# A change to a kernel

A Trainium2 kernel in raw Bass. Each change is traced through the code before it is run; then its result is given, and at the end why.

## The inputs

From the reference program:

~~~python
D_MODEL = 1024
BATCH = 1
SEQ = 512
DEPTH = 2
N_MIXERS = 2
SB_HEADS = 16
SB_HEAD_DIM = D_MODEL // SB_HEADS
Q_BLOCK = 128
HG_EXPAND = 128
HG_HEADS = D_MODEL // HG_EXPAND
HG_KEY_DIM = HG_EXPAND
HG_VAL_DIM = D_MODEL // HG_HEADS
HG_CHUNK = 64
D_FF = 4 * D_MODEL
N_SB = (DEPTH + N_MIXERS - 1) // N_MIXERS
N_HG = DEPTH // N_MIXERS
EPS = 1e-6
CHUNK = 64
CONV_K = 4
GLA_HEADS = 4
GLA_DK = 64
GLA_DV = 128
GLA_QK = GLA_HEADS * GLA_DK
GLA_WIDTH = GLA_HEADS * GLA_DV
GLA_GATE_RANK = 16
GLA_GATE_TEMP = 16.0
DIFF_HEADS = 4
DIFF_DH = 64
DIFF_DV = 2 * DIFF_DH
DIFF_QK = DIFF_HEADS * 2 * DIFF_DH
DIFF_WIDTH = DIFF_HEADS * DIFF_DV
MIX_WIDTH = GLA_WIDTH + DIFF_WIDTH
GLA_CONV_WIDTH = 2 * GLA_QK + GLA_WIDTH
SPLIT_SIZES = (GLA_QK, GLA_QK, GLA_WIDTH, GLA_GATE_RANK, GLA_WIDTH,
               DIFF_QK, DIFF_QK, DIFF_WIDTH, DIFF_WIDTH)
IN_WIDTH = 2 * GLA_QK + 2 * GLA_WIDTH + GLA_GATE_RANK + 2 * DIFF_QK + 2 * DIFF_WIDTH
_drawn_inputs = setup_inputs
def setup_inputs(seed=0):
    out = dict(first_inputs(seed))
    for name, value in second_inputs(seed + 1).items():
        if name != "x":
            out[name + "_2"] = value
    return out
def setup_inputs(seed=0):
    import zlib
    import numpy as np
    out = dict(_drawn_inputs(seed))
    spreads = {}
    factors = {'norm_gains': 2.988,
     'sb_q_gain': 8.0,
     'sb_k_gain': 8.0,
     'hg_norm_gain': 8.0,
     'b_ada_2': 3.701,
     'norm_g_2': 8.0,
     'w_gk_2': 3.286,
     'b_gk_2': 8.0,
     'gla_norm_g_2': 8.0,
     'qn_g_2': 8.0,
     'kn_g_2': 8.0,
     'lam_q1_2': 8.0,
     'lam_k1_2': 8.0,
     'lam_q2_2': 6.952,
     'lam_k2_2': 8.0,
     'diff_norm_g_2': 8.0}
    for name, (base, spread) in spreads.items():
        noise = np.random.default_rng([zlib.crc32(name.encode()), seed]).standard_normal(out[name].shape)
        drawn = base * np.exp(spread * noise) if base else spread * noise
        out[name] = __import__('jax').numpy.asarray(drawn.astype(out[name].dtype))
    for name, factor in factors.items():
        out[name] = (out[name] * factor).astype(out[name].dtype)
    return out
~~~

## The kernel

This version passes the check below. Parts that the changes do not touch are left out, as marked.

~~~python
import math
from contextlib import ExitStack
import numpy as np
import concourse.bass as bass
from concourse import mybir
P = 128
SEQ = 512
D_MODEL = 1024
KT = D_MODEL // P
ST = SEQ // P
D_FF = 4 * D_MODEL
FH = D_FF // 2 // P
# ... lines 13 to 15 left out
DH = 64
PAIRS = D_MODEL // P
HG_HEADS = D_MODEL // P
CHUNK = 64
NCH = SEQ // CHUNK
DIFF_HEADS = 4
GLA_PAIRS = 2
# ... lines 23 to 32 left out
T_ATT_O = T_ATT + 3 * PAIRS
# ... lines 34 to 37 left out
T_B2 = T_MLP1 + 2 * (FH + 2 * KT)
B2_TILES = 1 + 6 * GLA_PAIRS + 4 * DIFF_HEADS + KT
T_END = T_B2 + 2 * B2_TILES
RAW = 4
# ... lines 42 to 50 left out
M_ONES, M_HEADS, M_ID, M_NEGTRI, M_NEGONE, M_MASK = range(6)
R_ID, R_NEGTRI, R_NEGONE, R_MASK = range(4)
# ... lines 53 to 57 left out
    for name, width in [("ng00", KT), ("ng01", KT), ("ng10", KT), ("ng11", KT), ("qg", 1), ("kg", 1), ("hgg", 1),
                        ("c", KT)]:
# ... lines 60 to 62 left out
        for name, width in [("norm_g", KT), ("b_ada", MOD_TILES), ("conv", 4 * KT), ("b_gk", 2), ("gla_g", 1),
                            ("qn", 1), ("kn", 1), ("diff_g", 1), ("lam", 4)]:
# ... lines 65 to 68 left out
class At:
    def __init__(self, rep, j=None, body=0):
        if isinstance(j, int):
            rep, j = rep + j * body, None
        self.rep, self.j, self.body = rep, j, body
    def __add__(self, k):
        return At(self.rep + k, self.j, self.body)
    def of(self, mul, add=0):
        v = self.rep * mul + add
        return v if self.j is None else self.j * (self.body * mul) + v
    @property
    def v(self):
        return self.of(1)
    def map(self, mul, add=0):
        return At(self.rep * mul + add, self.j, self.body * mul)
def build_program(nc, stream, ada_w, x_in, vecs_in, mats_in, lvmask_in, wgk_in, y_out, upto="all"):
    with ExitStack() as ctx:
# ... lines 86 to 111 left out
        scr2 = sb("scr2", [P, 16, SEQ], F32)
# ... lines 113 to 116 left out
        ps_g = [psum(f"ps_g{i}", [P, SEQ]) for i in range(2)]
        ps_z = [psum(f"ps_z{i}", [P, SEQ]) for i in range(3)]
# ... lines 119 to 126 left out
        tile_used = sem("tile_used")
        x_ready = sem("x_ready")
# ... lines 129 to 141 left out
        def ev(name):
            if name not in s:
                s[name] = sem(name)
            return s[name]
        def vec(name, k=0):
            return vecs[:, VC[name] + k:VC[name] + k + 1]
        def raw_slot(t):
            return t.rep % (RAW - 1) if t.rep < T_ATT_O else (t.rep - T_ATT_O) % RAW
        def raw_count(t):
            if t.rep < T_ATT_O:
                ring, before, n = RAW - 1, 0, t.rep
            else:
                ring, n = RAW, t.rep - T_ATT_O
                before = T_ATT_O // (RAW - 1) if raw_slot(t) < RAW - 1 else 0
            v = 16 * (before + n // ring + 1)
            return v if t.j is None else t.j * (16 * (t.body // ring)) + v
        def split_hi(act, t):
            act.wait_ge(raw_in[raw_slot(t)], raw_count(t))
            if t.rep >= 2:
                act.wait_ge(tile_used, t.of(1, -1))
            nc.scalar.activation(w_hi[:, t.rep % 2], raw[:, raw_slot(t)], ACT.Copy).then_inc(whi_ready, 1)
        def split_lo(pool, t):
            pool.wait_ge(whi_ready, t.of(1, 1))
            nc.gpsimd.tensor_tensor(w_lo[:, t.rep % 2], raw[:, raw_slot(t)], w_hi[:, t.rep % 2].bitcast(F32),
                                    ALU.subtract).then_inc(wlo_ready, 1)
        def gemm(pe, t, o, rhs, kts, first, last, waits=None, free=None):
            pe.wait_ge(wlo_ready, t.of(1, 1))
            if free:
                pe.wait_ge(*free)
            bank = ps_g[o % 2]
            for n, (k, kk) in enumerate(kts):
                if waits is not None:
                    waits(pe, k)
                hi, lo = rhs(k)
                for m, (w, r) in enumerate([(w_hi, hi), (w_hi, lo), (w_lo, hi)]):
                    ins = nc.tensor.matmul(bank[:], w[:, t.rep % 2, kk], r, start=(first and n == 0 and m == 0),
                                           stop=(last and n == len(kts) - 1 and m == 2))
            if kts[-1][1] == KT - 1:
                ins.then_inc(tile_used, 1)
        def h_rhs(k):
            return h_hi[:, k], h_lo[:, k]
        def a_rhs(k):
            return a_hi(k), a_lo(k)
        ALL = [(k, k) for k in range(KT)]
# ... lines 186 to 195 left out
        def norm_act(act, n, shift=None):
            act.wait_ge(nstat_ready, n + 1)
            act.activation(rstd_x, ps_s[:], ACT.Ln, bias=small[:, 0:1], scale=1.0 / D_MODEL).then_inc(nln_done, 1)
            act.wait_ge(nln_done, n + 1)
            act.activation(rstd_x, rstd_x, ACT.Exp, scale=-0.5).then_inc(nrstd_ready, 1)
            for k in range(KT):
                act.wait_ge(h_tmp, KT * n + k + 1)
                if shift is None:
                    act.activation(h_hi[:, k], tmp_x[k % 2], ACT.Copy).then_inc(hhi_ready, 1)
                else:
                    act.activation(h_hi[:, k], tmp_x[k % 2], ACT.Identity, bias=shift(k)).then_inc(hhi_ready, 1)
        def norm_dve(dve, n, gain, shift=None, tiles_before=0):
            dve.wait_ge(nrstd_ready, n + 1)
            nc.vector.memset(acc[:], 0.0).then_inc(acc_zero, 1)
            if tiles_before:
                dve.wait_ge(tile_used, tiles_before)
            for k in range(KT):
# ... lines 213 to 216 left out
                nc.vector.scalar_tensor_tensor(tmp_x[k % 2], x[:, k], gain(k), rstd_x, ALU.mult,
                                               ALU.mult).then_inc(h_tmp, 1)
# ... lines 219 to 221 left out
        def lo_part(dve, n, k, shift):
            dve.wait_ge(hhi_ready, KT * n + k + 1)
            hi = h_hi[:, k].bitcast(F32)
            if shift is None:
                nc.vector.tensor_tensor(h_lo[:, k], tmp_x[k % 2], hi, ALU.subtract).then_inc(h_ready, 1)
            else:
                nc.vector.scalar_tensor_tensor(h_lo[:, k], tmp_x[k % 2], shift(k), hi, ALU.add,
                                               ALU.subtract).then_inc(h_ready, 1)
# ... lines 230 to 238 stand in the diff
                nc.vector.scalar_tensor_tensor(xd, bank, gate(d), xd, ALU.mult, ALU.add).then_inc(x_ready, 1)
            if squares:
                sum_dve(dve, q)
        def sum_dve(dve, q):
            dve.wait_ge(xsq_ready, q.of(1, 1))
            dve.wait_ge(acc_ready, q.v)
            nc.vector.tensor_tensor(acc[:], acc[:], xsq[q.rep % 2], ALU.add).then_inc(acc_ready, 1)
        def square_act(act, d, r, q):
            act.wait_ge(x_ready, r.of(1, 1))
# ... lines 248 to 250 left out
        def prologue_act(act):
            c3 = small[:, 16:24]
            act.activation(c3, c3, ACT.Exp, scale=-1.0).then_inc(csil_act, 1)
            act.wait_ge(csil_act, 1)
            act.activation(c3, c3, ACT.Ln, bias=1.0).then_inc(csil_act, 1)
# ... lines 256 to 259 left out
        class Unit:
# ... lines 261 to 264 left out
            def act_square(self, act, n, src):
                if n.rep:
                    act.wait_ge(self.stat_ready, n.v)
                act.activation(self.sq, src, ACT.Square).then_inc(self.sq_ready, 1)
# ... lines 269 to 274 left out
            def act_rstd(self, act, n, used, k):
# ... lines 276 to 278 left out
                act.activation(self.rstd, ps_s[:], ACT.Ln, bias=small[:, 0:1],
                               scale=1.0 / self.width).then_inc(self.ln_done, 1)
                act.wait_ge(self.ln_done, n.of(1, 1))
                act.activation(self.rstd, self.rstd, ACT.Exp, scale=-0.5).then_inc(self.rstd_ready, 1)
        class Turn:
# ... lines 284 to 286 left out
            def pe(self, pe, n, src):
# ... lines 288 to 290 left out
                for i in range(ST):
                    ins = nc.tensor.transpose(ps_t[:, i * P:(i + 1) * P], src[:, i * P:(i + 1) * P],
# ... lines 293 to 297 left out
        class LogSig:
# ... lines 299 to 306 left out
            def act(self, act, n):
                act.wait_ge(self.abs_ready, n.of(1, 1))
                act.activation(self.buf, self.buf, ACT.Exp, scale=-1.0).then_inc(self.exp_done, 1)
                act.wait_ge(self.exp_done, n.of(1, 1))
                act.activation(self.buf, self.buf, ACT.Ln, bias=1.0).then_inc(self.ln_ready, 1)
            def dve_min(self, dve, n, src, dst):
                dve.wait_ge(self.ln_ready, n.of(1, 1))
                return nc.vector.scalar_tensor_tensor(dst, src, 0.0, self.buf, ALU.min,
                                                      ALU.subtract).then_inc(self.ready, 1)
# ... lines 316 to 332 left out
        def att_z(pe, a, h):
# ... lines 334 to 338 left out
            for i in (0, 1, 3, 2):
# ... lines 340 to 343 left out
                ins = nc.tensor.matmul(ps_z[c][:, col:col + P], mats_r[:, R_ID], mats_r[:, R_MASK], start=False,
# ... lines 345 to 347 left out
        def att_tri(pe, a, h):
            H = a.map(2, h)
            def add(i, j, last=False):
                (ci, coli), (cj, colj) = Z_AT[i], Z_AT[j]
                w, col = SEQ - P * j, coli + P * (j - i)
                for n, part in enumerate((sp_hi, sp_lo)):
                    ins = nc.tensor.matmul(ps_z[ci][:, col:col + w], mats_r[:, R_NEGTRI if i == j else R_NEGONE],
# ... lines 355 to 367 left out
        def att_pv(pe, a, h):
# ... lines 369 to 373 left out
            for i in range(ST):
                c, col = Z_AT[i]
                w = SEQ - P * i
                ins = nc.tensor.matmul(ps_o[:, P * i:SEQ], vtok[a.rep % 2][:, P * i:P * i + P],
# ... lines 378 to 500 left out
        def pipelined3(eng, step, n):
# ... lines 502 to 506 left out
            step(eng, At(n - 1), At(n - 2), At(n - 3))
            step(eng, None, At(n - 1), At(n - 2))
            step(eng, None, None, At(n - 1))
        def out_steps(eng, step, T, R, Q):
            for d in range(KT):
# ... lines 512 to 520 stand in the diff
        def out_act(act, T, R, Q, squares=True, last=False, begun=False):
            def step(t, d, r, q):
                if not (begun and d.rep == 0):
                    split_hi(act, t + 1)
                if squares:
# ... lines 526 to 532 stand in the diff
            def step(t, d, r, q):
                if not (begun and d.rep == 0):
# ... lines 535 to 541 stand in the diff
            out_steps(dve, lambda t, d, r, q: resid_dve(dve, t, d, r, q, gate, squares), T, R, Q)
        r_b = [scr[:, 8], scr[:, 9]]
        s_b = [scr[:, 10], scr[:, 11]]
        relu_done, asq_ready, ahi_ready, a_ready = ev("relu_done"), ev("asq_ready"), ev("ahi_ready"), ev("a_ready")
# ... lines 546 to 554 left out
        def before(u):
# ... lines 556 to 568 left out
        def modulation_dve(dve, i):
            slot = i.rep % ADA
            dve.wait_ge(ada_in[slot], (i.rep // ADA + 1) * 16 if i.j is None else i.j * 16 + (i.rep // ADA * 16 + 16))
# ... lines 572 to 639 left out
        def ffn_dve(dve, m, T, n, R, Q):
            for half in range(2):
                for quarter in (2 * half, 2 * half + 1):
                    hi, lo = (a_hi0, a_lo0) if quarter % 2 == 0 else (a_hi1, a_lo1)
                    for j in quarter_loop(dve, m, quarter):
                        for k in range(4):
# ... lines 646 to 650 left out
                            dve.wait_ge(a_ready, before(u))
                            nc.vector.tensor_tensor(s_b[k % 2], r_b[k % 2], r_b[k % 2],
                                                    ALU.mult).then_inc(asq_ready, 1)
                            dve.wait_ge(asq_ready, u.of(1, 1))
                            dve.wait_ge(ahi_ready, u.of(1, 1))
                            nc.vector.tensor_tensor(lo[:, at], s_b[k % 2], hi[:, at].bitcast(F32),
                                                    ALU.subtract).then_inc(a_ready, 1)
# ... lines 658 to 664 stand in the diff
            dve.wait_ge(mod_ready, 2 * m + 1)
            g = vecs[:, VC[f"norm_g{m}"]:VC[f"norm_g{m}"] + KT]
            nc.vector.scalar_tensor_tensor(mod[:, m, KT:2 * KT], mod[:, m, KT:2 * KT], 1.0, g, ALU.add,
                                           ALU.mult).then_inc(mod_ready, 1)
# ... lines 669 to 685 left out
        def hg_level_pe(pe, a, n):
# ... lines 687 to 700 left out
            for i in range(ST):
                ts = slice(P * i, P * i + P)
                ins = nc.tensor.matmul(ps_z[n % 3][:, ts], k[:, ts], q[:, ts], start=True, stop=True)
            ins.then_inc(hlev_ready, 1)
        def hg_inter_pe(pe, a):
            def part(bank, col, k, j):
# ... lines 707 to 717 left out
        def hg_pv_pe(pe, a):
# ... lines 719 to 722 left out
            for i in range(ST):
                for j in range(i, ST):
                    s = sd_b[:, P * i:P * i + P] if i == j else si_b[:, P * INTER[i, j]:P * INTER[i, j] + P]
                    ins = nc.tensor.matmul(ps_o[:, P * j:P * j + P], hv[a.rep % 2][:, P * i:P * i + P], s,
# ... lines 727 to 770 left out
        def hg_front_act(act, g, part):
# ... lines 772 to 784 left out
            else:
                n = g.map(3, part - 1)
                dst, done = (qq[par], hqe_ready) if part == 2 else (sg[par], hsg_ready)
# ... lines 788 to 822 left out
        def hg_front_dve(dve, g, part, stage=0):
# ... lines 824 to 830 left out
            bank = ps_g[(part) % 2][:]
# ... lines 832 to 943 left out
        def hg_pool(pool, g, a, b):
# ... lines 945 to 949 left out
            elif a: split_lo(pool, At(T_HG_O + 1))
            for i, l in enumerate([(2, 3), (4, 5), (6, 7)]):
                if a:
                    for k in l:
                        hg_d_pool(pool, a, k)
# ... lines 955 to 996 stand in the diff
        def swish_n(c, it, l):
            return l * len(SWISH) + SWISH.index((c, it)) + 1
        def item_n(it, l, per=1):
            return (l * (GLA_PAIRS if it[0] == "gla" else DIFF_HEADS) + it[1]) * per
        def parity(it):
            return ITEMS.index(it) % 2
        res = [[scr[:, 6 * i + k] for k in range(6)] for i in range(2)]
        cv_b, bls_b, gx_b, glr_b = [scr[:, 12], scr[:, 13]], scr[:, 14], scr[:, 15], scr[:, 16]
        gb_b = [scr2[:, 0], scr2[:, 1]]
        bsq_b, brstd_b, bot_b, bvT_b = (scr2[:, 2 + i] for i in range(4))
        dec_b, ktok_b, vtok_b = scr2[:, 6], scr2[:, 7], [scr2[:, 8], scr2[:, 9]]
        st_b = scr2[:, 10:12].rearrange("p a s -> p (a s)")
        at_b = scr2[:, 6:10]
# ... lines 1010 to 1015 stand in the diff
        gdec_ready, gdec_exp, gdec_end, gk_ready = ev("gdec_ready"), ev("gdec_exp"), ev("gdec_end"), ev("gk_ready")
        gu_ready, gs_ready, go_ready = ev("gu_ready"), ev("gs_ready"), ev("go_ready")
        ds_ready, dmask_ready, dmax_ready, dneg_ready, dexp_ready = (ev("ds_ready"), ev("dmask_ready"),
                                                                     ev("dmax_ready"), ev("dneg_ready"), ev("dexp_ready"))
# ... lines 1020 to 1022 left out
        bog_ready, bohi_ready, bolo_ready = ev("bog_ready"), ev("bohi_ready"), ev("bolo_ready")
        N_BACK = 2 * GLA_PAIRS + DIFF_HEADS
        def out_n(it, m, l):
            return l * N_BACK + (2 * it[1] + m if it[0] == "gla" else 2 * GLA_PAIRS + it[1])
        def reader(tile, l):
            if tile == 0:
                return glr_ready, l + 1
# ... lines 1030 to 1036 stand in the diff
                return bstd_used, nth(STATS, ("qk"[c], ("diff", h)), l).v + 1
            if c == 2:
                return dv_ready, item_n(("diff", h), l) + 1
            return bres_ready, swish_n(c, ("diff", h), l)
        def stat_src(name, it, l):
            t = T_B2 + l * B2_TILES + FIRST_TILE[it]
# ... lines 1043 to 1048 stand in the diff
                it = s[-1]
                if s[0] == "gemm":
                    tile, half = s[1], s[2]
                    gemm(pe, At(T + tile), T + tile, h_rhs, H2 if half else H1, not half, bool(half),
                         h_waits(4 + l) if tile == 0 else None,
                         reader(tile - 2, l) if tile >= 2 and not half else None)
                elif s[0] == "gate":
                    p = s[1]
# ... lines 1057 to 1062 stand in the diff
                    if n.v:
                        pe.wait_ge(b_unit.ln_done, n.v)
                    nc.tensor.matmul(ps_s[:], mats[:, stat_src(s[1], it, l)[1]], bsq_b, start=True,
                                     stop=True).then_inc(b_unit.stat_ready, 1)
                elif s[0] == "turn":
                    src = {"k": res[parity(it)][1], 0: res[parity(it)][2], 1: res[parity(it)][3], "v": bvT_b}[s[1]]
# ... lines 1069 to 1071 left out
                    elif s[1] in (0, 1):
                        pe.wait_ge(bres_ready, swish_n(2 + s[1], it, l))
                    else:
                        pe.wait_ge(dv_ready, item_n(it, l) + 1)
                    if n.v:
                        pe.wait_ge(b_turn.done, n.v)
                    for i in range(ST):
                        ts = slice(P * i, P * i + P)
                        ins = nc.tensor.transpose(ps_t[:, ts], src[:, ts], mats[:, M_ID])
                    ins.then_inc(b_turn.turned, 1)
                elif s[0] == "update":
                    pe.wait_ge(b_turn.done, nth(TURNS, (1, it), l).v + 1)
                    for c in range(NCH):
                        r = slice(CHUNK * (c % 2), CHUNK * (c % 2) + CHUNK)
                        for m in range(2):
                            ins = nc.tensor.matmul(
                                ps_z[c % 2][DH * m:DH * m + DH, P * (c // 2):P * (c // 2) + P],
                                ktok_b[r, P * (c // 2) + DH * m:P * (c // 2) + DH * m + DH],
                                vtok_b[m][r, P * (c // 2):P * (c // 2) + P], start=True, stop=True,
                                skip_group_check=True)
                    ins.then_inc(gu_ready, 1)
                elif s[0] == "read":
                    n = item_n(it, l)
                    pe.wait_ge(gs_ready, (n + 1) * NCH)
                    pe.wait_ge(bog_ready, out_n(it, 0, l))
                    pe.wait_ge(bres_ready, swish_n(0, it, l))
                    for m in range(2):
                        r = slice(DH * m, DH * m + DH)
                        for c in range(NCH):
                            cs = slice(CHUNK * c, CHUNK * c + CHUNK)
                            ins = nc.tensor.matmul((ps_o if m == 0 else ps_z[2])[:, cs], st_b[r, P * c:P * c + P],
                                                   res[parity(it)][0][r, cs], start=True, stop=True)
                        ins.then_inc(go_ready, 1)
                elif s[0] == "scores":
                    j, w = s[1], P * (s[1] + 1)
                    pe.wait_ge(bstd_used, nth(STATS, ("k", it), l).v + 1)
                    pe.wait_ge(dexp_ready, (item_n(it, l) * ST + j) * 2)
                    for m in range(2):
                        r = slice(DH * m, DH * m + DH)
                        nc.tensor.matmul(ps_z[m][:, 0:w], res[parity(it)][0][r, P * j:P * j + P],
                                         res[parity(it)][1][r, 0:w], start=True, stop=True).then_inc(ds_ready, 1)
                elif s[0] == "attn":
# ... lines 1114 to 1116 left out
                    for i in range(j + 1):
                        ts = slice(P * i, P * i + P)
                        ins = nc.tensor.transpose(ps_z[2][:, ts], p_b[j % 2][0][:, ts], mats[:, M_ID])
                    ins.then_inc(dturned, 1)
                elif s[0] == "pv":
                    pe.wait_ge(dat_ready, (item_n(it, l) + 1) * ST)
                    pe.wait_ge(bog_ready, out_n(it, 0, l))
                    for i in range(ST):
                        ins = nc.tensor.matmul(ps_o[:, P * i:SEQ], res[parity(it)][2][:, P * i:P * i + P],
                                               at_b[:, i, P * i:SEQ], start=(i == 0), stop=(i == ST - 1))
                    ins.then_inc(dpv_ready, 1)
        def b2_act(act, l):
            T = T_B2 + l * B2_TILES
            for s in STEPS:
                it = s[-1]
                if s[0] == "gemm" and s[2] == 0:
                    split_hi(act, At(T + s[1] + 1))
# ... lines 1134 to 1145 stand in the diff
                    tile = FIRST_TILE[it] + s[1]
                    act.wait_ge(tile_used, T + tile + 1)
                    bank = ps_g[(T + tile) % 2][:]
                    if s[1] < 2:
                        b_unit.act_square(act, nth(STATS, ("qk"[s[1]], it), l), bank)
                    else:
                        n = nth(TURNS, ("v", it), l)
# ... lines 1153 to 1159 stand in the diff
                        act.wait_ge(go_ready, item_n(it, l, 2) + s[1] + 1)
                        b_unit.act_square(act, n, src[:])
# ... lines 1162 to 1168 stand in the diff
                        act.wait_ge(bog_ready, k + 1)
                        act.activation(a_hi0[:, k % N_BACK], bot_b, ACT.Copy).then_inc(bohi_ready, 1)
                elif s[0] == "decay":
                    act.wait_ge(gdec_ready, item_n(it, l) + 1)
                    act.activation(dec_b, dec_b, ACT.Exp, scale=-1.0 / 16).then_inc(gdec_exp, 1)
                    act.wait_ge(gs_ready, item_n(it, l) * NCH)
                    act.activation(sml[:, 0:NCH], gb_b[it[1]][:, CHUNK - 1:SEQ:CHUNK], ACT.Exp,
                                   scale=1.0 / 16).then_inc(gdec_end, 1)
# ... lines 1177 to 1187 left out
        def b2_silu_dve(dve, l, c, it, src):
            dve.wait_ge(bexp_ready, swish_n(c, it, l))
            dst = res[parity(it)][c]
            scale = float(DH) ** -0.5 if it[0] == "gla" and c == 0 else 1.0
# ... lines 1192 to 1207 stand in the diff
                        cs = slice(CHUNK * c, CHUNK * c + CHUNK)
                        nc.vector.tensor_tensor_scan(gb_b[p][:, cs], mats[:, M_ONES, 0:CHUNK], gx_b[:, cs], 0.0,
                                                     ALU.mult, ALU.add).then_inc(gb_ready, 1)
                elif s[0] == "evac" and (it[0] == "gla" or s[1] == 3):
                    tile, c = FIRST_TILE[it] + s[1], s[1]
# ... lines 1213 to 1245 stand in the diff
                    dve.wait_ge(b_unit.rstd_ready, n + 1)
                    if s[1] in ("q", "k"):
                        gain = vec(f"qn{l}") if s[1] == "q" else small[:, 3 + l:4 + l]
                        nc.vector.scalar_tensor_tensor(res[parity(it)]["qk".index(s[1])], src[:], gain, brstd_b,
                                                       ALU.mult, ALU.mult).then_inc(bstd_used, 1)
# ... lines 1251 to 1253 left out
                    gain = vec(f"gla_g{l}") if it[0] == "gla" else small[:, 5 + l:6 + l]
                    dve.wait_ge(bolo_ready, k)
                    nc.vector.scalar_tensor_tensor(bot_b, src[:], gain, brstd_b, ALU.mult,
                                                   ALU.mult).then_inc(bstd_used, 1)
# ... lines 1258 to 1270 stand in the diff
                    nc.vector.tensor_tensor(k, k, dec_b, ALU.mult).then_inc(gk_ready, 1)
                elif s[0] == "update":
                    n = item_n(it, l)
# ... lines 1274 to 1276 left out
                    for c in range(NCH):
# ... lines 1278 to 1280 left out
                        else:
                            dve.wait_ge(gs_ready, n * NCH + c)
                            nc.vector.scalar_tensor_tensor(st_b[:, P * c:P * c + P], st_b[:, P * (c - 1):P * c],
                                                           sml[:, c:c + 1], u, ALU.mult, ALU.add).then_inc(gs_ready, 1)
                elif s[0] == "scores":
                    j, w = s[1], P * (s[1] + 1)
                    for m in range(2):
# ... lines 1288 to 1290 left out
                        nc.vector.memset(ps_z[m][0:CHUNK, w - CHUNK:w], NEG).then_inc(dmask_ready, 1)
                        dve.wait_ge(dmask_ready, n + 1)
                        nc.vector.reduce_max(sml[:, 16 + k:17 + k], ps_z[m][:, 0:w], AX.X).then_inc(dmax_ready, 1)
                        dve.wait_ge(dmax_ready, n + 1)
                        nc.vector.tensor_scalar(sml[:, 24 + k:25 + k], sml[:, 16 + k:17 + k], -1.0, None,
                                                ALU.mult).then_inc(dneg_ready, 1)
# ... lines 1297 to 1301 left out
                    nc.vector.tensor_scalar(sml[:, 41 + 2 * j:42 + 2 * j], sml[:, 41 + 2 * j:42 + 2 * j],
                                            sml[:, 48 + l:49 + l], None, ALU.mult).then_inc(dscale_ready, 1)
                    p0, p1 = p_b[j % 2][0][:, 0:w], p_b[j % 2][1][:, 0:w]
                    nc.vector.tensor_scalar(p0, p0, sml[:, 40 + 2 * j:41 + 2 * j], None, ALU.mult).then_inc(dp_ready, 1)
                    dve.wait_ge(dp_ready, n + 1)
                    dve.wait_ge(dscale_ready, n + 1)
                    nc.vector.scalar_tensor_tensor(p0, p1, sml[:, 41 + 2 * j:42 + 2 * j], p0, ALU.mult,
                                                   ALU.add).then_inc(dattn_ready, 1)
                elif s[0] == "attn":
# ... lines 1311 to 1313 left out
                    nc.vector.tensor_copy(at_b[:, 0:j + 1, P * j:P * j + P],
                                          ps_z[2][:, 0:P * (j + 1)].rearrange("p (i q) -> p i q", q=P)
                                          ).then_inc(dat_ready, 1)
        def b2_pool(pool, l):
            T = T_B2 + l * B2_TILES
# ... lines 1319 to 1324 stand in the diff
                    pool.wait_ge(gk_ready, item_n(it, l))
                    g = blocks(gb_b[it[1]], CHUNK)
                    nc.gpsimd.tensor_tensor(blocks(dec_b, CHUNK), g,
                                            g[:, :, CHUNK - 1:CHUNK].to_broadcast([P, NCH, CHUNK]),
# ... lines 1329 to 1335 left out
        def _(sp):
# ... lines 1337 to 1356 left out
            for k in range(KT):
                sp.wait_ge(x_ready, R_LAST[upto] - KT + k + 1)
# ... lines 1359 to 1361 left out
        def _(pe):
# ... lines 1363 to 1367 left out
            out_pe(pe, T_ATT_O, 0, KT, lambda e, k: e.wait_ge(olo_ready, 2 * PAIRS) if k == KT - 1 else None)
# ... lines 1369 to 1371 left out
            if on("hg"):
                norm_pe(pe, 2)
                pipelined3(pe, hg_pe, HG_HEADS)
                out_begun_pe(pe, T_HG_O, 3 * KT, lambda e, k: e.wait_ge(holo_ready, k + 1), OUT_C)
            if on("mlp1"):
                norm_pe(pe, 3)
                ffn_pe(pe, 1, T_MLP1, 3, 4 * KT, 4 * KT)
# ... lines 1379 to 1386 stand in the diff
            act.wait_ge(matr_ready, 6)
            prologue_act(act)
            for k in range(KT):
# ... lines 1390 to 1400 left out
            if on("hg"):
                norm_act(act, 2)
                pipelined3(act, hg_act, HG_HEADS)
                out_act(act, T_HG_O, 3 * KT, 3 * KT, begun=True)
            if on("mlp1"):
                norm_act(act, 3)
                ffn_act(act, 1, T_MLP1, 3, 4 * KT, 4 * KT)
# ... lines 1408 to 1414 stand in the diff
            nc.vector.memset(small[:, 0:1], EPS).then_inc(matr_ready, 1)
            dve.wait_ge(const_in, 64)
            nc.vector.tensor_copy(mats_r[:], mats[:, M_ID:M_ID + 4]).then_inc(matr_ready, 1)
            nc.vector.tensor_scalar(small[:, 1:2], vec("kg"), float(DH) ** -0.5, None, ALU.mult).then_inc(matr_ready, 1)
            c = vecs[:, VC["c"]:VC["c"] + KT]
            absolute(small[:, 16:24], c).then_inc(matr_ready, 1)
            for l in range(2):
# ... lines 1422 to 1425 left out
                nc.vector.tensor_tensor(sml[:, 52 + 2 * l:54 + 2 * l], q, k, ALU.mult).then_inc(matr_ready, 1)
# ... lines 1427 to 1434 left out
            nc.vector.tensor_tensor(csil, c, small[:, 16:24], ALU.mult).then_inc(csil_dve, 1)
            dve.wait_ge(csil_act, 4)
            for l in range(2):
                nc.vector.tensor_scalar(sml[:, 60:61], sml[:, 56 + 2 * l:57 + 2 * l], LAM_INIT[l], None,
                                        ALU.add).then_inc(lam_ready, 1)
# ... lines 1440 to 1464 left out
        def _(pool):
# ... lines 1466 to 1470 left out
            if on("hg"):
                pipelined3(pool, hg_pool, HG_HEADS)
                out_pool(pool, T_HG_O, 3 * KT, 3 * KT, begun=True)
            if on("mlp1"):
# ... lines 1475 to 1481 stand in the diff
        return np.stack(picked)
    def ffn(w1, w2):
        out = []
        for half in range(2):
            out.append(tiles(w1, [half * FH * P + P * i for i in range(FH)]))
            rows = w2[half * FH * P:(half + 1) * FH * P]
            up, down = tiles(rows[:D_MODEL], [P * d for d in range(KT)]), tiles(rows[D_MODEL:], [P * d for d in range(KT)])
# ... lines 1489 to 1538 left out
~~~

## The check

Each version is built for the chip and then run in the instruction-level simulator with its race detector on. The run must end, and the outputs must be finite and agree with the reference within bounds. A version can fail by a data race, a semaphore race, a deadlock, NaN or inf, wrong values, a read of memory that it has not written, or a refusal by the build. The simulator fills memory that was never written with NaN and refuses most reads of bytes that still belong to an earlier tile.

## Change 1, to the kernel above

~~~diff
--- before.py
+++ after.py
@@ -230,9 +230,9 @@
         def h_waits(n):
             return lambda pe, k: pe.wait_ge(h_ready, KT * n + k + 1)
         xsq = [scr[:, 12], scr[:, 13]]
-        def resid_dve(dve, t, d, r, q, gate=None, squares=True):
+        def resid_dve(dve, t, d, r, q, gate=None, squares=True, down=False):
             dve.wait_ge(tile_used, t.of(1, 1))
-            xd, bank = x[:, d.v], ps_g[d.rep % 2][:]
+            xd, bank = x[:, d.v], ps_g[(d if down else t).rep % 2][:]
             if gate is None:
                 nc.vector.tensor_tensor(xd, bank, xd, ALU.add).then_inc(x_ready, 1)
             else:
@@ -512,9 +512,9 @@
                 step(At(T + d), At(d), At(R + d), At(Q + d))
         def out_begun_pe(pe, T, R, ready, kts):
             for d in range(2):
-                gemm(pe, At(T + d), d, a_rhs, kts, False, True, ready)
+                gemm(pe, At(T + d), T + d, a_rhs, kts, False, True, ready)
             for d in range(2, KT):
-                gemm(pe, At(T + d), d, a_rhs, ALL, True, True, None, (x_ready, R + d - 1))
+                gemm(pe, At(T + d), T + d, a_rhs, ALL, True, True, None, (x_ready, R + d - 1))
         def out_pe(pe, T, R, Q, waits):
             out_steps(pe, lambda t, d, r, q: gemm(pe, t, d.rep, a_rhs, ALL, True, True, waits,
                                                   (x_ready, r.of(1, -1)) if r.rep else None), T, R, Q)
@@ -526,7 +526,7 @@
                     square_act(act, d, r, q)
             if last:
                 for d in range(KT - 1):
-                    step(At(T + d), None, None, None)
+                    step(At(T + d), At(d), None, None)
             else:
                 out_steps(act, step, T, R, Q)
         def out_pool(pool, T, R, Q, last=False, begun=False):
@@ -535,7 +535,7 @@
                     split_lo(pool, t + 1)
             if last:
                 for d in range(KT - 1):
-                    step(At(T + d), None, None, None)
+                    step(At(T + d), At(d), None, None)
             else:
                 out_steps(pool, step, T, R, Q)
         def out_dve(dve, T, R, Q, gate=None, squares=True):
@@ -658,7 +658,7 @@
                 with dve.Fori(0, KT // 2) as j:
                     for k in range(2):
                         t, d, r, q = ffn_down_tile(T, R, Q, half, j, k)
-                        resid_dve(dve, t + 1, d, r, q, None, half == 1)
+                        resid_dve(dve, t + 1, d, r, q, None, half == 1, True)
             dve.wait_ge(ada_used, MOD_TILES * (m + 1))
             nc.vector.tensor_tensor(mod[:, m], ps_t[:, 0:MOD_TILES], vecs[:, VC[f"b_ada{m}"]:VC[f"b_ada{m}"] + MOD_TILES],
                                     ALU.add).then_inc(mod_ready, 1)
@@ -955,42 +955,57 @@
                 if g: split_lo(pool, t + (i + 2))
         ITEMS = [("gla", p) for p in range(GLA_PAIRS)] + [("diff", h) for h in range(DIFF_HEADS)]
         FIRST_TILE = {it: 1 + 6 * it[1] if it[0] == "gla" else 1 + 6 * GLA_PAIRS + 4 * it[1] for it in ITEMS}
-        GLA_BACK = [[("decay",)], [("turn", "k")], [("turn", 0)], [("turn", 1)], [("update",)], [("read",)],
-                    [("stat", 0)], [("stat", 1)]]
-        DIFF_BACK = [[("scores", 0)], [("scores", 1)], [("attn", 0), ("scores", 2)], [("attn", 1), ("scores", 3)],
-                     [("attn", 2)], [("attn", 3)], [("pv",)], [("stat", "o")]]
+        OWN = {"gla": {}, "diff": {1: [("evac", 0)], 2: [("stat", "q")], 3: [("evac", 1)], 4: [("stat", "k")],
+                                   5: [("evac", 2)], 6: [("turn", "v")], 7: [("evac", 3)], 8: [("evac2", 3)],
+                                   9: [("evac3", 3)]}}
+        for _c in range(6):
+            for _i, _name in enumerate(("evac", "evac2", "evac3")):
+                OWN["gla"].setdefault(2 * _c + 1 + _i, []).insert(0, (_name, _c))
+        BACK = {("gla", "gla"): {0: [("decay",)], 1: [("decay2",)], 2: [("turn", 0)], 4: [("turn", 1)],
+                                 6: [("turn", "k")], 8: [("update",)], 10: [("read",), ("square", 0)],
+                                 11: [("stat", 0), ("square", 1)], 12: [("olo", 0)], 13: [("stat", 1)],
+                                 14: [("olo", 1)]},
+                ("gla", "diff"): {0: [("decay",)], 1: [("decay2",), ("turn", 0)], 2: [("turn", 1)],
+                                  3: [("turn", "k")], 4: [("update",)], 6: [("read",), ("square", 0)],
+                                  7: [("stat", 0), ("square", 1)], 8: [("olo", 0)], 9: [("stat", 1)],
+                                  10: [("olo", 1)]},
+                ("diff", "diff"): {0: [("scores", 0)], 1: [("scores", 1)], 2: [("attn", 0), ("scores", 2)],
+                                   4: [("attn", 1), ("scores", 3)], 5: [("attn", 2)], 7: [("attn", 3)],
+                                   8: [("pv",), ("square", "o")], 9: [("stat", "o")], 10: [("olo", "o")]}}
+        DRAIN = [[(0, 0, 3)], [(1, 0, 3)], [(0, 3, 5), (1, 3, 4)], [], [(1, 4, 6)], [(0, 5, 7)], [], [(1, 6, 7)]]
         def schedule():
             steps = [("gemm", 0, 0), ("gemm", 0, 1), ("gate_in",)]
+            left = {}
             before = None
             for it in ITEMS + [None]:
-                back = [] if before is None else (GLA_BACK if before[0] == "gla" else DIFF_BACK)
+                n = 0 if it is None else (12 if it[0] == "gla" else 8)
+                due = [list(left.get(i, [])) for i in range(16)]
+                if before:
+                    back = BACK[before[0], it[0] if it else "diff"]
+                    for i in back:
+                        due[i] += [s + (before,) for s in back[i]]
+                if it:
+                    for i in OWN[it[0]]:
+                        due[i] += [s + (it,) for s in OWN[it[0]][i]]
+                    if it[0] == "gla":
+                        due[2].append(("gate", it[1]))
+                        due[3].insert(0, ("gate2", it[1]))
+                for half in range(n):
+                    steps.append(("gemm", FIRST_TILE[it] + half // 2, half % 2))
+                    steps += due[half]
+                left = {i - n: due[i] for i in range(n, 16) if due[i]}
                 if it is None:
-                    steps += [s + (before,) for part in back for s in part]
-                    break
-                n = 6 if it[0] == "gla" else 4
-                late = []
-                for half in range(2 * n):
-                    tile = half // 2
-                    steps.append(("gemm", FIRST_TILE[it] + tile, half % 2))
-                    if half % 2 == 0:
-                        steps += late
-                        late = []
-                    else:
-                        steps.append(("evac", tile, it))
-                        if it[0] == "diff":
-                            late = {0: [("stat", "q", it)], 1: [("stat", "k", it)], 2: [("turn", "v", it)],
-                                    3: []}[tile]
-                    if half == 1 and before is None:
-                        steps += [("gate", 0), ("gate", 1)]
-                    for i, part in enumerate(back):
-                        if (i + 1) * 2 * n // 8 - 1 == half:
-                            steps += [s + (before,) for s in part]
+                    steps.append(("split",))
+                    for i in range(16):
+                        if i < len(DRAIN):
+                            steps += [("out",) + d for d in DRAIN[i]]
+                        steps += due[i]
                 before = it
             return steps
         STEPS = schedule()
         STATS = [s[1:] for s in STEPS if s[0] == "stat"]
         TURNS = [s[1:] for s in STEPS if s[0] == "turn"]
-        SWISH = [s[1:] for s in STEPS if s[0] == "evac" and (s[2][0] == "gla" or s[1] == 3)]
+        SWISH = [s[1:] for s in STEPS if s[0] == "evac3"]
         SILUS = [s if s[0] == "gate" else s[1:] for s in STEPS if s[0] == "gate" or s[1:] in SWISH and s[0] == "evac"]
         def nth(order, key, l):
             return At(l * len(order) + order.index(key))
@@ -1010,6 +1025,7 @@
         p_b = [[scr2[:, 10 + 2 * j + m] for m in range(2)] for j in range(2)]
         b_ls, b_turn = LogSig("b_ls", bls_b), Turn("b_turn")
         b_unit = Unit("b_unit", M_HEADS, DH, bsq_b, brstd_b)
+        cv_first = ev("cv_first")
         bstd_used, bexp_ready, bres_ready, cv_done, dv_ready = (ev("bstd_used"), ev("bexp_ready"), ev("bres_ready"),
                                                                 ev("cv_done"), ev("dv_ready"))
         glr_ready, gate_ready, gx_ready, gb_ready = ev("glr_ready"), ev("gate_ready"), ev("gx_ready"), ev("gb_ready")
@@ -1030,7 +1046,7 @@
             if tile < FIRST_TILE["diff", 0]:
                 p, c = divmod(tile - 1, 6)
                 if c < 4:
-                    return cv_done, (l * GLA_PAIRS + p) * 16 + 4 * c + 4
+                    return cv_done, (l * GLA_PAIRS + p) * 12 + 3 * c + 3
                 return bres_ready, swish_n(c, ("gla", p), l)
             h, c = divmod(tile - FIRST_TILE["diff", 0], 4)
             if c < 2:
@@ -1043,6 +1059,10 @@
             if name in ("q", "k"):
                 return ps_g[(t + "qk".index(name)) % 2], M_HEADS, DH
             return (ps_z[2] if name == 1 else ps_o), M_ONES, P
+        def conv_tile(c, it):
+            return {0: it[1], 1: 2 + it[1], 2: 4 + 2 * it[1], 3: 5 + 2 * it[1]}[c]
+        def silu_src(c, it, l):
+            return cv_b[c % 2] if it[0] == "gla" and c < 4 else ps_g[(T_B2 + l * B2_TILES + FIRST_TILE[it] + c) % 2][:]
         def b2_pe(pe, l):
             T = T_B2 + l * B2_TILES
             for s in STEPS:
@@ -1057,6 +1077,11 @@
                     pe.wait_ge(glr_ready, l + 1)
                     nc.tensor.matmul(ps_z[p][:], wgk[:, l, P * p:P * p + P], glr_b[0:GATE_RANK], start=True,
                                      stop=True).then_inc(gate_ready, 1)
+                elif s[0] == "out":
+                    d, k0, k1 = s[1:]
+                    tile = B2_TILES - KT + d
+                    gemm(pe, At(T + tile), T + tile, a_rhs, ALL[k0:k1], k0 == 0, False,
+                         lambda e, k: e.wait_ge(bolo_ready, l * N_BACK + k + 1), reader(tile - 2, l) if k0 == 0 else None)
                 elif s[0] == "stat":
                     n = nth(STATS, s[1:], l)
                     pe.wait_ge(b_unit.sq_ready, n.v + 1)
@@ -1134,12 +1159,25 @@
                 elif s[0] == "gate_in":
                     act.wait_ge(tile_used, T + 1)
                     act.activation(glr_b[0:GATE_RANK], ps_g[T % 2][0:GATE_RANK], ACT.Copy).then_inc(glr_ready, 1)
+                elif s[0] == "split":
+                    split_hi(act, At(T + B2_TILES - KT + 1))
                 elif s[0] == "gate":
+                    p = s[1]
+                    act.wait_ge(gate_ready, l * 2 + p + 1)
+                    act.wait_ge(gb_ready, (l * 2 + p) * NCH)
+                    act.activation(gx_b, ps_z[p][:], ACT.Identity, bias=vec(f"b_gk{l}", p)).then_inc(gx_ready, 1)
                     b_ls.act(act, nth(SILUS, s, l))
                 elif s[0] == "evac" and (it[0] == "gla" or s[1] == 3):
-                    n = nth(SILUS, s[1:], l)
-                    b_ls.act(act, n)
-                    act.wait_ge(b_ls.ready, n.v + 1)
+                    c = s[1]
+                    if c < 4 and it[0] == "gla":
+                        act.wait_ge(tile_used, T + FIRST_TILE[it] + c + 1)
+                        if swish_n(c, it, l) > 2:
+                            act.wait_ge(bres_ready, swish_n(c, it, l) - 2)
+                        act.activation(cv_b[c % 2], ps_g[(T + FIRST_TILE[it] + c) % 2][:], ACT.Copy,
+                                       scale=vec(f"conv{l}", 3 * KT + conv_tile(c, it))).then_inc(cv_first, 1)
+                    b_ls.act(act, nth(SILUS, s[1:], l))
+                elif s[0] == "evac2":
+                    act.wait_ge(b_ls.ready, nth(SILUS, s[1:], l).v + 1)
                     dst = res[parity(it)][s[1]]
                     act.activation(dst, dst, ACT.Exp).then_inc(bexp_ready, 1)
                 elif s[0] == "evac":
@@ -1153,7 +1191,7 @@
                         if n.v:
                             act.wait_ge(b_turn.turned, n.v)
                         act.activation(bvT_b, bank, ACT.Copy).then_inc(dv_ready, 1)
-                elif s[0] == "stat":
+                elif s[0] == "square":
                     n = nth(STATS, s[1:], l)
                     src, mat, width = stat_src(s[1], it, l)
                     if s[1] in (0, 1):
@@ -1162,7 +1200,9 @@
                     elif s[1] == "o":
                         act.wait_ge(dpv_ready, item_n(it, l) + 1)
                         b_unit.act_square(act, n, src[:])
-                    b_unit.width = width
+                elif s[0] == "stat":
+                    n = nth(STATS, s[1:], l)
+                    b_unit.width = stat_src(s[1], it, l)[2]
                     b_unit.act_rstd(act, n, bstd_used, n.v)
                     if s[1] not in ("q", "k"):
                         k = out_n(it, s[1] if it[0] == "gla" else 0, l)
@@ -1192,16 +1232,14 @@
             nc.vector.scalar_tensor_tensor(dst, dst, scale, src, ALU.mult, ALU.mult).then_inc(bres_ready, 1)
         def b2_dve(dve, l):
             T = T_B2 + l * B2_TILES
-            held = None
             for s in STEPS:
                 it = s[-1]
                 if s[0] == "gate":
                     p, n = s[1], nth(SILUS, s, l)
-                    dve.wait_ge(gate_ready, l * 2 + p + 1)
-                    dve.wait_ge(gb_ready, (l * 2 + p) * NCH)
-                    nc.vector.tensor_scalar(gx_b, ps_z[p][:], vec(f"b_gk{l}", p), None, ALU.add).then_inc(gx_ready, 1)
                     dve.wait_ge(gx_ready, l * 2 + p + 1)
                     b_ls.dve_abs(dve, n, gx_b)
+                elif s[0] == "gate2":
+                    p, n = s[1], nth(SILUS, ("gate", s[1]), l)
                     b_ls.dve_min(dve, n, gx_b, gx_b)
                     dve.wait_ge(b_ls.ready, n.v + 1)
                     for c in range(NCH):
@@ -1213,33 +1251,22 @@
                     n = nth(SILUS, (c, it), l)
                     bank = ps_g[(T + tile) % 2]
                     dve.wait_ge(tile_used, T + tile + 1)
-                    src = bank[:]
+                    src = silu_src(c, it, l)
                     if it[0] == "gla" and c < 4:
-                        src = cv_b[c % 2]
-                        feat = {0: it[1], 1: 2 + it[1], 2: 4 + 2 * it[1], 3: 5 + 2 * it[1]}[c]
-                        done = (l * GLA_PAIRS + it[1]) * 16 + 4 * c
-                        for tap in range(4):
-                            wt = vec(f"conv{l}", (3 - tap) * KT + feat)
-                            if tap == 0:
-                                if swish_n(c, it, l) > 2:
-                                    dve.wait_ge(bres_ready, swish_n(c, it, l) - 2)
-                                ins = nc.vector.tensor_scalar(src, bank[:], wt, None, ALU.mult)
-                            else:
-                                dve.wait_ge(cv_done, done + tap)
-                                ins = nc.vector.scalar_tensor_tensor(src[:, tap:SEQ], bank[:, 0:SEQ - tap], wt,
-                                                                     src[:, tap:SEQ], ALU.mult, ALU.add)
-                            ins.then_inc(cv_done, 1)
-                        if held:
-                            b2_silu_dve(dve, *held)
-                        dve.wait_ge(cv_done, done + 4)
-                    elif held:
-                        b2_silu_dve(dve, *held)
+                        dve.wait_ge(cv_first, (l * GLA_PAIRS + it[1]) * 4 + c + 1)
+                        done = (l * GLA_PAIRS + it[1]) * 12 + 3 * c
+                        for tap in range(1, 4):
+                            if tap > 1:
+                                dve.wait_ge(cv_done, done + tap - 1)
+                            nc.vector.scalar_tensor_tensor(src[:, tap:SEQ], bank[:, 0:SEQ - tap],
+                                                           vec(f"conv{l}", (3 - tap) * KT + conv_tile(c, it)),
+                                                           src[:, tap:SEQ], ALU.mult, ALU.add).then_inc(cv_done, 1)
+                        dve.wait_ge(cv_done, done + 3)
                     b_ls.dve_abs(dve, n, src)
-                    b_ls.dve_min(dve, n, src, res[parity(it)][c])
-                    held = (l, c, it, src)
-                    if c == 3 and it[0] == "diff" or c == 5:
-                        b2_silu_dve(dve, *held)
-                        held = None
+                elif s[0] == "evac2":
+                    b_ls.dve_min(dve, nth(SILUS, s[1:], l), silu_src(s[1], it, l), res[parity(it)][s[1]])
+                elif s[0] == "evac3":
+                    b2_silu_dve(dve, l, s[1], it, silu_src(s[1], it, l))
                 elif s[0] == "stat":
                     n = nth(STATS, s[1:], l).v
                     src = stat_src(s[1], it, l)[0]
@@ -1258,13 +1285,15 @@
                     dve.wait_ge(bstd_used, n + 1)
                     z = res[parity(it)][4 + m] if it[0] == "gla" else res[parity(it)][3]
                     nc.vector.tensor_tensor(bot_b, bot_b, z, ALU.mult).then_inc(bog_ready, 1)
+                elif s[0] == "olo":
+                    k = out_n(it, s[1] if it[0] == "gla" else 0, l)
                     dve.wait_ge(bohi_ready, k + 1)
                     nc.vector.tensor_tensor(a_lo0[:, k % N_BACK], bot_b, a_hi0[:, k % N_BACK].bitcast(F32),
                                             ALU.subtract).then_inc(bolo_ready, 1)
                 elif s[0] == "turn":
                     dst = {"k": ktok_b, 0: vtok_b[0], 1: vtok_b[1], "v": res[parity(it)][2]}[s[1]]
                     b_turn.dve(dve, nth(TURNS, s[1:], l), dst)
-                elif s[0] == "decay":
+                elif s[0] == "decay2":
                     dve.wait_ge(gdec_exp, item_n(it, l) + 1)
                     dve.wait_ge(bres_ready, swish_n(1, it, l))
                     k = res[parity(it)][1]
@@ -1319,6 +1348,8 @@
             for s in STEPS:
                 if s[0] == "gemm" and s[2] == 0:
                     split_lo(pool, At(T + s[1] + 1))
+                elif s[0] == "split":
+                    split_lo(pool, At(T + B2_TILES - KT + 1))
                 elif s[0] == "decay":
                     it = s[-1]
                     pool.wait_ge(gb_ready, (l * 2 + it[1] + 1) * NCH)
@@ -1379,8 +1410,8 @@
             for l in range(2 if on("all") else 0):
                 norm_pe(pe, 4 + l)
                 b2_pe(pe, l)
-                out_pe(pe, T_B2 + l * B2_TILES + B2_TILES - KT, (6 + l) * KT, (5 + l) * KT,
-                       lambda e, k: e.wait_ge(bolo_ready, (l + 1) * N_BACK) if k == KT - 1 else None)
+                out_begun_pe(pe, T_B2 + l * B2_TILES + B2_TILES - KT, (6 + l) * KT,
+                             lambda e, k: e.wait_ge(bolo_ready, (l + 1) * N_BACK), ALL[KT - 1:])
         @block.scalar
         def _(act):
             act.preload_act_table_set(EXP_LN)
@@ -1408,7 +1439,7 @@
             for l in range(2 if on("all") else 0):
                 norm_act(act, 4 + l, lambda k: mod[:, l, k:k + 1])
                 b2_act(act, l)
-                out_act(act, T_B2 + l * B2_TILES + B2_TILES - KT, (6 + l) * KT, (5 + l) * KT, l == 0, l == 1)
+                out_act(act, T_B2 + l * B2_TILES + B2_TILES - KT, (6 + l) * KT, (5 + l) * KT, l == 0, l == 1, True)
         @block.vector
         def _(dve):
             nc.vector.memset(acc[:], 0.0).then_inc(acc_zero, 1)
@@ -1475,7 +1506,7 @@
                 ffn_pool(pool, 1, T_MLP1, 3, 4 * KT, 4 * KT)
             for l in range(2 if on("all") else 0):
                 b2_pool(pool, l)
-                out_pool(pool, T_B2 + l * B2_TILES + B2_TILES - KT, (6 + l) * KT, (5 + l) * KT, l == 1)
+                out_pool(pool, T_B2 + l * B2_TILES + B2_TILES - KT, (6 + l) * KT, (5 + l) * KT, l == 1, True)
 def lay_out(np, a):
     def tiles(w, cols):
         picked = [w[:, c:c + P].reshape(KT, P, P).transpose(1, 0, 2).reshape(P, KT * P) for c in cols]
~~~

### Trace

1. Hunks in order.
   - `resid_dve` picks the `ps_g` bank by `t`, or by `d` when `down`. `out_begun_pe` picks its bank by `T + d`.
   - The `last` loops of `out_act` and `out_pool` pass `At(d)`. `ffn_dve` passes `down=True`.
   - `schedule` is rebuilt from `OWN`, `BACK` and `DRAIN`, with a `left` carry. `SWISH` now comes from "evac3".
   - New semaphore `cv_first`. `cv_done` now counts 3 per tile.
   - New helpers `conv_tile` and `silu_src`.
   - PE gains "out" steps, which are partial gemms into `ps_g`.
   - ACT gains "split", the gate bias add into `gx_b`, the first conv tap into `cv_b`, and separate "evac2" and "square" steps.
   - DVE splits gate, evac and olo over steps. "decay2" takes over the k scaling.
   - Pool gains "split".
   - The b2 output stage uses `out_begun_pe` with `ALL[KT - 1:]`, and `out_act`/`out_pool` with `begun=True`.

2. Do the output banks agree? With `B2_TILES` = 1+12+16+8 = 37, the output tiles of layer l are T+29 .. T+36. The "out" step uses `T + tile` as `o`, `out_begun_pe` uses `T + d` with T already moved by 29, and `resid_dve` uses `t.rep`. All three give the same parity, so the banks agree here. For attention, `out_pe` still uses `d.rep` while `resid_dve` uses `t`. That needs an even `T_ATT_O`; `T_ATT` is left out, so the printed lines do not decide it.

3. Are the weight splits in step? The gemm of tile 28 runs `split_hi(act, At(T + s[1] + 1))`, which is tile 29. "split" does tile 30, waiting `tile_used` at T+29. `begun` skips d=0, and d=1 then splits T+31. Each tile is split once, and Pool mirrors this. A partial gemm increments `tile_used` only if `kts[-1][1] == KT - 1`; the drain pieces end at k=6 and the final piece is k=7, so there is one increment per tile.

4. The conv change: ACT writes `cv_b[c % 2]` after `tile_used` and after `bres_ready` at `swish_n - 2`, which is when the earlier user's silu has finished. DVE waits `cv_first` at (l*2+p)*4+c+1, then taps 1 to 3 wait `done + tap - 1`. The reader's value `(l * GLA_PAIRS + p) * 12 + 3 * c + 3` equals `done + 3`, and the first tap's read precedes `cv_first`. The sequence is ordered.

5. `LogSig` has one buffer. For gla, half 1 is evac 0, half 2 is evac2 0 then gate, and half 3 is gate2, evac 1, evac3 0. `dve_min` of one item comes before `dve_abs` of the next on DVE, and `SILUS` is drawn in the same order evac 0, gate, evac 1. For `bsq_b`, ("gla","diff") gives square 0 (6), stat 0 then square 1 (7), stat 1 (9), after stat k (4). The order of squares matches `STATS`.

6. Now the drain. For it = diff 3, with before = diff 2, the `due` lists begin with `left` and receive back items first and own items afterwards. `BACK["diff", "diff"]` puts pv and square at 8, stat "o" at 9 and olo at 10. `OWN["diff"]` puts evac2 at 8 and evac3 at 9. So due[8] = [pv d2, square d2, evac2 d3], due[9] = [stat o d2, evac3 d3] and due[10] = [olo d2]. With n = 8 these become `left` 0, 1 and 2.

7. For it = None, n is 0. The tail emits split, then per i the `DRAIN[i]` entries first and `due[i]` second:
   - i=0: out(0,0,3); pv d2, square d2, evac2 d3, scores 0 d3.
   - i=1: out(1,0,3); stat o d2, evac3 d3, scores 1 d3.
   - i=2: out(0,3,5), out(1,3,4); olo d2, and so on.

8. What does out(1,0,3) wait for on PE? Its tile is 37-8+1 = 30, and k0 == 0, so `free` is `reader(28, l)`. `divmod(28 - 13, 4)` = (3, 3), so the result is `return bres_ready, swish_n(c, ("diff", h), l)`. `SWISH` has 6+6+4 = 16 entries per layer and diff 3 is the last, so for l = 0 the value is 16. `gemm` executes `pe.wait_ge(*free)` before its first matmul. For comparison out(0,0,3) uses `reader(27)`, which is `dv_ready` of diff 3 from "evac" 2 at half 5, already passed.

9. Who brings `bres_ready` to 16? Only `b2_silu_dve` at evac3 of diff 3; 15 earlier silus give 15. On DVE that step follows stat o d2 in due[1]. The DVE stat branch has `dve.wait_ge(b_unit.rstd_ready, n + 1)`, with n the index of ("o", diff 2) in `STATS`. All n earlier stats supply exactly n increments, so the next one must come from `act_rstd` for diff 2.

10. Can ACT produce that increment without PE? Its Ln reads `ps_s`, which PE fills in its own "stat" branch by `nc.tensor.matmul(ps_s[:], ...)` with `.then_inc(b_unit.stat_ready, 1)`. Lines 276 to 278 of `act_rstd`, ahead of the Ln, are left out. A wait on `stat_ready` must lie there for the read of `ps_s` to be ordered; otherwise it would race with PE.

11. Where is that PE matmul? In due[1], after out(1,0,3). PE has one instruction stream with its own program counter, and the architecture page of the Trainium skill says engines meet only through semaphores, so PE cannot pass the blocked wait to reach the stat. The cycle is: PE out(1) waits `bres_ready` 16 from DVE evac3; DVE is held before it at stat d2 on `rstd_ready`; ACT waits `stat_ready`; PE issues that matmul only after out(1).

12. Could earlier work release it? PE issues pv d2 and scores 0 d3 at i=0, before out(1), so DVE passes scores 0 and reaches stat d2. None of these raises `bres_ready`. In the body of the schedule the same dependency is met safely: the gemm that needs the previous diff item's c=3 bank is tile c=1, half 2, placed after due[1] with evac3. Only the drain puts the consumer ahead.

13. Remaining drain pieces: out(0,5,7) at i=5 needs `bolo_ready` l*8+7, from olo d2 at i=2. out(1,4,6) needs diff 1, and its olo falls at half 2 of diff 3. These would be satisfied if the tail were reached.

14. Weighing: the conv, split and bank changes close on printed waits, apart from the unseen parities of `T_ATT_O` and `T_HG_O`. The cycle of steps 8 to 11 holds on every schedule, at the end of the first b2 layer. Its one unprinted link is the ACT wait on `stat_ready`, without which the Ln read of `ps_s` would be unordered. The forecast is a deadlock.

Verdict before the run: it deadlocks (chance of passing: 4 in 100).

### Result

The version failed with a data race.

~~~text
RaceCondition: Single-core race (core 0)
READ(scr2) without proper synchronization with prior op WRITE(scr2) which is DVE instruction #1081, but this READ is only synchronized with DVE instructions through #1079.
Prior Instruction I-13444 : DVE TensorCopy wait:S[b_turn_turned]>=3 out=[dt.float32@scr2_set+3584:[[8192, 128], [1, 512]]] in=[dt.float32@ps_t_set:[[512, 128], [1, 512]]]  update:S[b_turn_done]++1
Current Instruction I-4858 :  PE Matmult wait:S[b_turn_done]>=2 out=[dt.float32@ps_z0_set:[[512, 64], [1, 128]]] in=[dt.float32@scr2_set+4096:[[8192, 64], [1, 128]], dt.float32@scr2_set+3584:[[8192, 64], [1, 64]]] start_tensor_calc=True stop_tensor_calc=True tile_size=(64, 64) tile_position=(0, 0) 
~~~

## Trying a fix

The prior write waits `b_turn_turned` >= 3 and fills `scr2` at +3584, which is 7 * 512: `ktok_b`. The current PE matmul reads those bytes after `b_turn_done` >= 2 only. It is the first "update", whose wait uses `nth(TURNS, (1, it), l)`. The old order was k, 0, 1; the new `BACK` puts "k" third, so index 1 plus 1 gives 2, one copy short. The wait must name the last turn, "k"; that keeps the new order and covers both `vtok_b` copies too. The trace's steps 8 to 11 also hold in the printed code: out(1, 0, 3) waits for `bres_ready` 16 ahead of the "stat" that leads to it. Moving that piece to the front of `DRAIN[2]` places it after evac3.

~~~diff
--- before.py
+++ after.py
@@ -973,5 +973,5 @@
                                    4: [("attn", 1), ("scores", 3)], 5: [("attn", 2)], 7: [("attn", 3)],
                                    8: [("pv",), ("square", "o")], 9: [("stat", "o")], 10: [("olo", "o")]}}
-        DRAIN = [[(0, 0, 3)], [(1, 0, 3)], [(0, 3, 5), (1, 3, 4)], [], [(1, 4, 6)], [(0, 5, 7)], [], [(1, 6, 7)]]
+        DRAIN = [[(0, 0, 3)], [], [(1, 0, 3), (0, 3, 5), (1, 3, 4)], [], [(1, 4, 6)], [(0, 5, 7)], [], [(1, 6, 7)]]
         def schedule():
             steps = [("gemm", 0, 0), ("gemm", 0, 1), ("gate_in",)]
@@ -1106,5 +1106,5 @@
                     ins.then_inc(b_turn.turned, 1)
                 elif s[0] == "update":
-                    pe.wait_ge(b_turn.done, nth(TURNS, (1, it), l).v + 1)
+                    pe.wait_ge(b_turn.done, nth(TURNS, ("k", it), l).v + 1)
                     for c in range(NCH):
                         r = slice(CHUNK * (c % 2), CHUNK * (c % 2) + CHUNK)
~~~

The first update now waits for 3 copies, and its "k" turn precedes it in both gla schedules, so no cycle arises. In the drain, PE issues the stat of diff 2 before it waits for `bres_ready` 16, and each output bank still gets k = 0 to 7 in order with one `tile_used`. Remaining risks are left-out waits that assumed the old turn or square order, and the parities of `T_ATT_O` and `T_HG_O`; they weigh less than the closed faults. Chance of passing: 77 in 100.

The patched version passed the check.

The pass confirms that the wait on ("k", it) orders the update after its copies, a real cure with the new turn order kept. The `DRAIN` edit went in with it, so no run shows the deadlock or tests that edit alone; it gives up only the earlier slot of out(1, 0, 3). The forecast's "one `tile_used`" holds per output tile, since each bank serves four. The patched version was not run on a chip.

## Why change 1 failed

The rule that decides the case is in the code and the message: a wait on one count does not cover the turns counted after it, so a wait that stands for several turns must name the last of them, unless another wait ahead of the read covers it. PE's own turn "k" already waits for done >= 2, so the update's wait added nothing. Before the change the order was k, 0, 1, and waiting for turn 1 covered all three.

The Trainium skill's architecture page adds that engines run in parallel and meet only through semaphores. A chip is exposed too: the update could multiply by stale `ktok_b` whenever the copy is late (not run).

The trace in hindsight. No step visited the `"update"` branch of PE. Step 5 compared orders only for `SILUS` and `STATS`: "The order of squares matches `STATS`." `TURNS` is drawn from the same `schedule`, and its order was silently taken as unchanged. The diff prints `2: [("turn", 0)]`, `4: [("turn", 1)]`, `6: [("turn", "k")]`, and the kernel above prints the update's wait on `(1, it)`, which no hunk touches.

Step 4 misstates one wait: taps 1 to 3 do not all wait on `cv_done`, because `if tap > 1` leaves tap 1 without it. Tap 1 is ordered by `cv_first` alone, so the slip hid no fault.

Step 14 therefore ranked wrongly: the race lies at the first gla item, long before the drain.

The deadlock of steps 8 to 11 recounts correctly (`reader(28, 0)` asks `bres_ready` 16, and 15 silus precede). It is likely a second fault, resting on the unprinted ACT wait, and no run showed it: the race stopped the first version. The patched version does not have it, because PE issues the diff 2 stat before out(1, 0, 3).

To carry over. When a schedule table reorders steps that share one counting semaphore, recompute every wait that names one of those steps as "the last", and check that its value, or another wait ahead of the read, covers the producer of each operand read after it.
